# A change to a kernel

A Trainium2 kernel in Tile. Each change is traced through the code before it is run; then its result is given, and at the end why.

## The inputs

From the reference program:

~~~python
D_MODEL = 1024
BATCH = 1
SEQ = 2048
DEPTH = 1
EXPAND = 2
D_MIX = EXPAND * D_MODEL
D_CONV = D_MIX // 2
D_LRU = D_MIX - D_CONV
N_CONV_HEADS = 8
N_LRU_HEADS = 16
LRU_HEAD_DIM = D_LRU // N_LRU_HEADS
SHORT_CONV_WIDTH = 3
LRU_CONV_WIDTH = 4
RG_LRU_C = 8.0
RMS_EPS = 1e-6
IN_COLS = 4 * D_CONV + 2 * D_LRU
kernel_name = "hymba_shortconv_rglru_hybrid"
_drawn_inputs = setup_inputs
def setup_inputs(seed: int = 0) -> dict:
    key = jax.random.key(seed)
    ks = jax.random.split(key, 16)
    f32 = jnp.float32
    x = jax.random.normal(ks[0], (BATCH, SEQ, D_MODEL), f32)
    ln_g = 1.0 + 0.02 * jax.random.normal(ks[1], (D_MODEL,), f32)
    w_in = jax.random.normal(ks[2], (D_MODEL, IN_COLS), f32) * D_MODEL ** -0.5
    conv_w = jax.random.normal(ks[3], (SHORT_CONV_WIDTH, D_CONV), f32) * SHORT_CONV_WIDTH ** -0.5
    lru_conv_w = jax.random.normal(ks[4], (LRU_CONV_WIDTH, D_LRU), f32) * LRU_CONV_WIDTH ** -0.5
    lru_conv_b = 0.02 * jax.random.normal(ks[5], (D_LRU,), f32)
    w_a = jax.random.normal(ks[6], (N_LRU_HEADS, LRU_HEAD_DIM, LRU_HEAD_DIM), f32) * LRU_HEAD_DIM ** -0.5
    b_a = 0.02 * jax.random.normal(ks[7], (D_LRU,), f32)
    w_i = jax.random.normal(ks[8], (N_LRU_HEADS, LRU_HEAD_DIM, LRU_HEAD_DIM), f32) * LRU_HEAD_DIM ** -0.5
    b_i = 0.02 * jax.random.normal(ks[9], (D_LRU,), f32)
    a_init = jax.random.uniform(ks[10], (D_LRU,), f32, minval=0.9, maxval=0.999)
    lam = jnp.log(a_init) - jnp.log1p(-a_init)
    conv_out_g = 1.0 + 0.02 * jax.random.normal(ks[11], (D_CONV,), f32)
    lru_out_g = 1.0 + 0.02 * jax.random.normal(ks[12], (D_LRU,), f32)
    w_out = jax.random.normal(ks[13], (D_MIX, D_MODEL), f32) * D_MIX ** -0.5
    final_g = 1.0 + 0.02 * jax.random.normal(ks[14], (D_MODEL,), f32)
    return {"x": x, "ln_g": ln_g, "w_in": w_in, "conv_w": conv_w,
            "lru_conv_w": lru_conv_w, "lru_conv_b": lru_conv_b,
            "w_a": w_a, "b_a": b_a, "w_i": w_i, "b_i": b_i, "lam": lam,
            "conv_out_g": conv_out_g, "lru_out_g": lru_out_g,
            "w_out": w_out, "final_g": final_g}
def setup_inputs(seed=0):
    import zlib
    import numpy as np
    out = dict(_drawn_inputs(seed))
    spreads = {}
    factors = {'ln_g': 2.87,
     'b_a': 8.0,
     'b_i': 8.0,
     'conv_out_g': 32.34,
     'lru_out_g': 32.691,
     'final_g': 8.26,
     'lru_conv_b': 3.058}
    for name, (base, spread) in spreads.items():
        noise = np.random.default_rng([zlib.crc32(name.encode()), seed]).standard_normal(out[name].shape)
        drawn = base * np.exp(spread * noise) if base else spread * noise
        out[name] = __import__('jax').numpy.asarray(drawn.astype(out[name].dtype))
    for name, factor in factors.items():
        out[name] = (out[name] * factor).astype(out[name].dtype)
    return out
~~~

## The kernel

This version passes the check below. Parts that the changes do not touch are left out, as marked.

~~~python
from contextlib import ExitStack
import numpy as np
import concourse.bass as bass
import concourse.bacc as bacc
import concourse.tile as tile
from concourse import mybir
from concourse.bass_utils import run_bass_kernel_spmd
from concourse.masks import make_identity
from concourse._compat import with_exitstack
F32 = mybir.dt.float32
F32R = mybir.dt.float32r
AF = mybir.ActivationFunctionType
ALU = mybir.AluOpType
P = 128
D = 1024
S = 2048
C = 512
NC = S // C
NB = C // P
KT = D // P
EPS = 1e-6
PE = mybir.EngineType.PE
R = 64
LN_G, CW, LW, LB, BA, BI, CG, LG = 0, 8, 32, 64, 72, 80, 88, 96
NPAR = 104
GB, GC, GX, GG, GLX, GLG = 0, 8, 16, 24, 32, 40
@with_exitstack
def hymba_kernel(ctx: ExitStack, tc: tile.TileContext, x, xt, w_in, par, lamc, w_gate, w_out, final_g, out):
    nc = tc.nc
    tp_ = ctx.enter_context(tc.tile_pool(name="tset", bufs=1))
    sp = ctx.enter_context(tc.tile_pool(name="sset", bufs=7))
    rawp = ctx.enter_context(tc.tile_pool(name="rawp", bufs=8))
    work = ctx.enter_context(tc.tile_pool(name="work", bufs=1))
    const = ctx.enter_context(tc.tile_pool(name="const", bufs=1))
    small = ctx.enter_context(tc.tile_pool(name="small", bufs=1))
    psu = ctx.enter_context(tc.tile_pool(name="psu", bufs=5, space=bass.MemoryType.PSUM))
    pss = ctx.enter_context(tc.tile_pool(name="pss", bufs=2, space=bass.MemoryType.PSUM))
    psn = ctx.enter_context(tc.tile_pool(name="psn", bufs=1, space=bass.MemoryType.PSUM))
    dram = ctx.enter_context(tc.tile_pool(name="dram", bufs=1, space=bass.MemoryType.DRAM))
    yd = [dram.tile([NB, P, 2 * KT, P], F32, name=f"yd{c}") for c in range(NC)]
    rsd = [dram.tile([NB, 3 * KT, P], F32, name=f"rsd{c}") for c in range(NC)]
    rsx = [dram.tile([NB, P], F32, name=f"rsx{c}") for c in range(2)]
    xnd = [dram.tile([KT, P, C], F32, name=f"xnd{c}") for c in range(2)]
    sd = [dram.tile([7, P, 2, C], F32, name=f"sd{n}") for n in range(3 * KT)]
    od = [dram.tile([P, D], F32, name=f"od{b}") for b in range(S // P)]
    def wt(tag, name, n=2 * C, dt=F32, bufs=1):
        return work.tile([P, n], dt, tag=tag, bufs=bufs, name=name)
    IG, O2, HL = 2, 2, 4
    def piece(name):
        return rawp.tile([P, C], F32, tag="raw", name=name)
    def aux(name):
        return small.tile([P, C], F32, tag="aux", bufs=4, name=name)
    xtags = [("ig", IG), ("ig", IG), ("t", 1), ("r", 1), ("o2", O2), ("o2", O2), ("u", 1)]
# ... lines 54 to 57 left out
    pt = const.tile([P, NPAR], F32, name="pt")
    nc.scalar.dma_start(pt, par)
    ident = const.tile([P, P], F32, name="ident")
    make_identity(nc, ident)
    eps = const.tile([P, 1], F32, name="eps")
    nc.vector.memset(eps, EPS)
    warm = const.tile([P, 1], F32, name="warm")
    nc.scalar.activation(out=warm, in_=eps, func=AF.Sqrt)
    sel = const.tile([P, 3 * R], F32R, name="sel")
    nc.gpsimd.memset(sel.bitcast(F32), 0.0)
    nc.gpsimd.memset(sel.bitcast(F32)[:, R:R + 1], 1.0)
    nc.gpsimd.memset(sel.bitcast(F32)[:64, 2 * R:2 * R + 1], 1.0)
    nc.gpsimd.memset(sel.bitcast(F32)[64:, 2 * R + KT:2 * R + KT + 1], 1.0)
    inv_hd = const.tile([R, 1], F32, name="inv_hd")
# ... lines 72 to 74 left out
    hx = const.tile([P, KT, 4], F32, name="hx")
    hp = const.tile([P, KT, 2], F32, name="hp")
    hl = const.tile([P, KT], F32, name="hl")
    klam = const.tile([P, KT], F32, name="klam")
    nklam = const.tile([P, KT], F32, name="nklam")
    def make_klam():
        lam = small.tile([P, KT], F32, tag="lam", name="lam")
        nc.sync.dma_start(lam, lamc)
        w = [small.tile([P, KT], F32, tag=f"kl{j}", name="kl") for j in range(4)]
        neg, s, s2, acc = w
        nc.vector.tensor_scalar(out=neg, in0=lam, scalar1=-1.0, scalar2=None, op0=ALU.mult)
        nc.vector.tensor_tensor(out=s, in0=lam, in1=neg, op=ALU.min)
        nc.scalar.activation(out=s, in_=s, func=AF.Exp)
        nc.vector.tensor_scalar(out=acc, in0=s, scalar1=2.0, scalar2=None, op0=ALU.add)
        nc.vector.reciprocal(out=acc, in_=acc)
        nc.vector.tensor_tensor(out=s, in0=s, in1=acc, op=ALU.mult)
        nc.vector.tensor_tensor(out=s2, in0=s, in1=s, op=ALU.mult)
        nc.vector.tensor_scalar(out=acc, in0=s2, scalar1=1.0 / 15, scalar2=1.0 / 13,
                                op0=ALU.mult, op1=ALU.add)
        for k in (11, 9, 7, 5, 3):
            nc.vector.tensor_tensor(out=acc, in0=acc, in1=s2, op=ALU.mult)
            nc.vector.tensor_scalar(out=acc, in0=acc, scalar1=1.0 / k, scalar2=None, op0=ALU.add)
        nc.vector.tensor_tensor(out=acc, in0=acc, in1=s2, op=ALU.mult)
        nc.vector.tensor_tensor(out=acc, in0=acc, in1=s, op=ALU.mult)
        nc.vector.tensor_tensor(out=acc, in0=acc, in1=s, op=ALU.add)
        nc.vector.tensor_scalar(out=neg, in0=neg, scalar1=0.0, scalar2=None, op0=ALU.max)
        nc.vector.scalar_tensor_tensor(out=acc, in0=acc, scalar=2.0, in1=neg,
                                       op0=ALU.mult, op1=ALU.add)
        nc.vector.tensor_scalar(out=nklam, in0=acc, scalar1=4.0, scalar2=None, op0=ALU.mult)
        nc.vector.tensor_scalar(out=klam, in0=acc, scalar1=-8.0, scalar2=None, op0=ALU.mult)
    due = []
    def at(slots, *fs):
        if slots == 0:
            for f in fs:
                f()
        else:
            due.append([slots, fs])
    def tick():
        for item in due:
            item[0] -= 1
        now = [item for item in due if item[0] <= 0]
        due[:] = [item for item in due if item[0] > 0]
        for item in now:
            for f in item[1]:
                f()
    def tt(out, a, b, op, eng=None):
        (eng or nc.vector).tensor_tensor(out=out, in0=a, in1=b, op=op)
    def low(v, hl, eng=None):
        tt(hl[1], v, hl[0].bitcast(F32), ALU.subtract, eng)
    def s_tile(dst, i):
        t = sp.tile([P, 2, C], F32R, tag="s", name="s")
        dst[i] = (t[:, 0, :], t[:, 1, :])
        return t
    def s_plan(n, r, dst):
        a11, a12, a21, a22 = r
        t, tiles = {}, {}
        def add(i):
            if i == 2:
                t[2] = aux("s1")
                tt(t[2], a21, a22, ALU.add)
            elif i == 1:
                t[1] = aux("s2")
                tt(t[1], t[2], a11, ALU.subtract)
            elif i == 3:
                tt(a21, a11, a21, ALU.subtract)
            else:
                tt(t[1], a12, t[1], ALU.subtract)
        def val(i):
            return {0: a11, 1: t.get(1), 2: t.get(2), 3: a21, 4: a12, 5: t.get(1), 6: a22}[i]
        def hi(i):
            tiles[i] = s_tile(dst, i)
            nc.scalar.copy(dst[i][0], val(i))
        def lo(i, eng=None):
            low(val(i), dst[i], eng)
            if 0 < n < 3 * KT:
                at(2 if eng else 1, lambda: nc.sync.dma_start(sd[n][i], tiles[i].bitcast(F32)))
        def hi6():
            nc.scalar.copy(dst[6][0], val(6))
        g = nc.gpsimd
        return [lambda: (add(2), add(1)),
                lambda: (hi(0), lo(0, g), add(3)),
                lambda: hi(1),
# ... lines 157 to 161 left out
                else (lambda: (hi(6), lo(6, g), lo(5)))]
    def s_loads(n, dst):
        def one(i):
            tile_ = s_tile(dst, i)
            nc.sync.dma_start(tile_.bitcast(F32), sd[n - 3 * KT][i])
        return [lambda: None] + [lambda i=i: one(i) for i in ORDER]
    ORDER = (0, 1, 3, 2, 4, 5, 6)
    LAST = (0, 1, 3, 2, 4, 6, 5)
    def t_tile(dst, i, j):
        hi = tp_.tile([P, C], F32R, tag=f"th{i}{j}", name="th")
        lo = tp_.tile([P, C], F32R, tag=f"tl{i}{j}", name="tl")
        return hi, lo
    class TPrep:
        def __init__(self, j, r, dst):
            self.j, self.r, self.dst, self.t = j, r, dst, {}
        def add(self, i):
            b11, b12, b21, b22 = (self.r.get(n) for n in range(4))
            t = self.t
            if i == 2:
                t[2] = aux("t1")
                tt(t[2], b12, b11, ALU.subtract)
            elif i == 1:
                t[1] = aux("t2")
                tt(t[1], b22, t[2], ALU.subtract)
            elif i == 3:
                tt(b12, b22, b12, ALU.subtract)
            else:
                tt(t[1], b21, t[1], ALU.subtract)
        def whole(self):
            b11, b12, b21, b22 = (self.r[n] for n in range(4))
            self.t = {1: b22, 2: b11}
            g = nc.gpsimd
            self.hi(0)
            self.hi(5)
            self.hi(4)
            self.lo(0)
            self.lo(5, g)
            self.lo(4, g)
            tt(b11, b12, b11, ALU.subtract)
            tt(b12, b22, b12, ALU.subtract)
            self.hi(3)
            self.hi(2)
            tt(b22, b22, b11, ALU.subtract)
            self.lo(2, g)
            self.lo(3)
            self.hi(1)
            tt(b21, b21, b22, ALU.subtract)
            self.lo(1)
            self.t[6] = b21
            self.dst[6, self.j] = hl = t_tile(self.dst, 6, self.j)
            nc.scalar.copy(hl[0], b21)
            low(b21, hl, g)
        def val(self, i):
            b11, b12, b21, b22 = (self.r.get(n) for n in range(4))
            return {0: b11, 1: self.t.get(1), 2: self.t.get(2), 3: b12, 4: b21, 5: b22,
                    6: self.t.get(1)}[i]
        def hi(self, i):
            self.dst[i, self.j] = hl = t_tile(self.dst, i, self.j)
            nc.scalar.copy(hl[0], self.val(i))
        def lo(self, i, eng=None):
            low(self.val(i), self.dst[i, self.j], eng)
    steps = [(kind, h, k) for h in range(2) for k in range(KT) for kind in "lab"]
    steps += [("o", ph, m) for ph in range(2) for m in range(KT)]
    cols = {"l": (GLX, GLG), "a": (GC, GX), "b": (GB, GG)}
    def set_of(n):
        kind, h, _ = steps[n]
        return h + (2 if kind == "o" else 0)
    def opens(n):
        return n > 0 and set_of(n) != set_of(n - 1)
    def load_s(n, d=2):
        kind, h, k = steps[n]
        r = [piece("raw") for _ in range(4)]
        r[1], r[2] = r[2], r[1]
        if kind != "o":
            for i in range(2):
                for q in range(2):
                    nc.sync.dma_start(r[2 * i + q], w_in[cols[kind][i] + k, q])
            return r
        for i in range(2):
            c, b = divmod(2 * k + i, NB)
            assert c < 2 or normed
            zr = None
            if n >= 6 * KT + 1:
                zr = wt(("u", "r")[i], "zr")
            for q in range(2):
                zz = r[2 * i + q].rearrange("p (k t) -> p k t", k=NB)
                zq = piece("zr") if zr is None else zr[:, q * C:(q + 1) * C]
                k0 = (1 - h) * KT + q * NB
                nc.sync.dma_start(zz, yd[c][b, :, k0:k0 + NB, :])
                zq = zq.rearrange("p (k t) -> p k t", k=NB)
                if h == 1:
                    nc.sync.dma_start(zq, rsd[c][b:b + 1, k0:k0 + NB, :].broadcast_to((P, NB, P)))
                else:
                    nc.sync.dma_start(zq[:64], rsd[c][b:b + 1, k0:k0 + NB, :].broadcast_to((64, NB, P)))
                    k0 += KT
                    nc.sync.dma_start(zq[64:], rsd[c][b:b + 1, k0:k0 + NB, :].broadcast_to((64, NB, P)))
                at(max(d + i, 1), lambda zz=zz, zq=zq: tt(zz, zz, zq, ALU.mult))
        return r
    def load_t(s, j, r, only=range(4)):
        for n in only:
            i, q = ((0, 0), (0, 1), (1, 1), (1, 0))[n]
            kt = j + i * NB
            if s == 1:
                src = xnd[q][kt]
            else:
                k = kt + (3 - s) * KT
                src = w_out[k * P:(k + 1) * P, q * C:(q + 1) * C]
            r[2 * i + q] = piece("traw")
            nc.sync.dma_start(r[2 * i + q], src)
    def rstd(rs, ss):
        nc.scalar.activation(out=rs, in_=ss, func=AF.Sqrt, scale=1.0 / D, bias=eps)
        nc.vector.reciprocal(out=rs, in_=rs)
    def norm_rows(b):
        junk = sp.tile([P, D], F32, tag="s", name="junk")
        ss = small.tile([P, 1], F32, tag="ss", bufs=4, name="ss")
        rs = small.tile([P, 1], F32, tag="rs", bufs=4, name="rs")
        nc.scalar.activation(out=junk, in_=x0[b], func=AF.Square, accum_out=ss)
        rstd(rs, ss)
        nc.vector.tensor_scalar(out=x0[b], in0=x0[b], scalar1=rs, scalar2=0.0,
                                op0=ALU.mult, op1=ALU.add)
    tpn = [0]
    def turn(c, kt, dst):
        pool, tag = ((pss, "s"), (psu, "u"))[tpn[0] % 2]
        tp = pool.tile([P, C], F32, tag=tag, name="tp")
        for b in range(NB):
            nc.tensor.transpose(tp[:, b * P:(b + 1) * P], x0[c * NB + b][:, kt * P:(kt + 1) * P], ident)
        g = pt[:, LN_G + kt:LN_G + kt + 1]
        if tpn[0] % 2:
            nc.scalar.activation(out=dst, in_=tp, func=AF.Copy, scale=g)
        else:
            nc.vector.tensor_scalar(out=dst, in0=tp, scalar1=g, scalar2=None, op0=ALU.mult)
        tpn[0] += 1
    def second_half():
        rs = [small.tile([P, NB], F32, tag="rs4", bufs=2, name="rs4") for _ in range(2)]
        def rows(c, b, ss):
            t = wt("hl", "xrow", bufs=HL)
            r0 = ((2 + c) * NB + b) * P
            nc.sync.dma_start(t, x[r0:r0 + P, :])
            at(3, lambda: nc.scalar.activation(out=t, in_=t, func=AF.Square, accum_out=ss[:, b:b + 1]))
        def root(c, ss):
            nc.scalar.activation(out=rs[c], in_=ss, func=AF.Sqrt, scale=1.0 / D, bias=eps)
            at(1, lambda: nc.vector.reciprocal(out=rs[c], in_=rs[c]))
            at(2, lambda: nc.sync.dma_start(rsx[c].rearrange("b p -> p b"), rs[c]))
        def cols(c, kt):
            t2 = wt("hl", "xcol", bufs=HL)
            rb, t = t2[:, 0:C], t2[:, C:2 * C]
            nc.sync.dma_start(rb.rearrange("p (b q) -> p b q", b=NB),
                              rsx[c].rearrange("(o b) p -> o b p", o=1).broadcast_to((P, NB, P)))
            nc.sync.dma_start(t, xt[kt * P:(kt + 1) * P, (2 + c) * C:(3 + c) * C])
            at(3, lambda: nc.vector.scalar_tensor_tensor(
                out=t, in0=t, scalar=pt[:, LN_G + kt:LN_G + kt + 1], in1=rb,
                op0=ALU.mult, op1=ALU.mult))
            at(4, lambda: nc.sync.dma_start(xnd[c][kt], t))
        free = [21 * k + s for k in range(KT) for s in (2, 15, 17, 20) if 21 * k + s > 14]
        ss = [small.tile([P, NB], F32, tag="ss4", bufs=2, name="ss4") for _ in range(2)]
        for c in range(2):
            for b in range(NB):
                at(free.pop(0) - 7, lambda c=c, b=b: rows(c, b, ss[c]))
            at(free[0] - 7, lambda c=c: root(c, ss[c]))
        for c in range(2):
            for kt in range(KT):
                at(free.pop(1) - 7, lambda c=c, kt=kt: cols(c, kt))
    norm_ps = [None, 0]
    normed = []
# ... lines 326 to 335 left out
    def head_sums(h, qh, ql, col, row):
        if norm_ps[1] == 0:
            norm_ps[0] = psn.tile([P, C], F32, tag="norm", name="norm_ps")[:R]
        for i in range(2):
            s0 = col - (32 * i + row)
            for q in (qh, ql):
                nc.tensor.matmul(norm_ps[0], sel[:, s0:s0 + R], q[:, i * C:(i + 1) * C],
                                 start=norm_ps[1] == 0, stop=norm_ps[1] == 8 * KT - 1)
                norm_ps[1] += 1
        if norm_ps[1] == 8 * KT:
            norm_ps[1] = 0
            at(1, lambda: head_norms(h))
    def finish(d0, h, kt, y, sil, gain, col, row):
        v = {}
        def f1():
            nc.vector.scalar_tensor_tensor(out=sil, in0=y, scalar=gain, in1=sil,
                                           op0=ALU.mult, op1=ALU.mult)
        def store():
            for i in range(2):
                nc.sync.dma_start(yd[2 * h + i][:, :, kt, :].rearrange("b p t -> p b t"),
                                  sil[:, i * C:(i + 1) * C].rearrange("p (b t) -> p b t", b=NB))
        def f2():
            nc.scalar.activation(out=y, in_=y, func=AF.Square)
            v["qh"] = wt("hl", "qh", dt=F32R, bufs=HL)
            nc.scalar.copy(v["qh"], y)
        def f3():
            v["ql"] = wt("hl", "ql", dt=F32R, bufs=HL)
            tt(v["ql"], y, v["qh"].bitcast(F32), ALU.subtract)
        at(d0, f1)
        at(d0 + 1, store)
        at(d0 + 2, f2)
        at(d0 + 3, f3)
        at(d0 + 6, lambda: head_sums(h, v["qh"], v["ql"], col, row))
    def silu(g):
        sg = [None]
        def f1():
            sg[0] = wt("ig", "sg", bufs=IG)
            nc.scalar.activation(out=sg[0], in_=g, func=AF.Sigmoid)
        at(2, f1)
        at(4, lambda: tt(g, g, sg[0], ALU.mult, nc.gpsimd))
    def load_gate_w(k):
        bd = aux("bd")[:, 0:2 * P].rearrange("p (h m) -> p h m", h=2)
        bh = small.tile([P, 2, P], F32R, tag="bh", name="bh")
        bl = small.tile([P, 2, P], F32R, tag="bl", name="bl")
        nc.sync.dma_start(bd, w_gate[k])
        def part():
            nc.gpsimd.tensor_scalar(out=bh, in0=bd, scalar1=1.0, scalar2=0.0, op0=ALU.mult, op1=ALU.add)
            nc.gpsimd.tensor_tensor(out=bl, in0=bd, in1=bh.bitcast(F32), op=ALU.subtract)
        at(3, part)
        return bh, bl
    LO, HI = slice(0, 64), slice(64, P)
    N2 = 2 * C
    def lru(h, k):
        o1 = wt("o1", "xl", n=N2 + 4)
        g = wt("o2", "gl", bufs=O2)
        if h == 0:
            nc.gpsimd.memset(o1[:, 0:4], 0.0)
# ... lines 393 to 400 left out
        def cj(j):
            nc.vector.scalar_tensor_tensor(out=v["u"], in0=o1[:, 1 + j:1 + j + N2], scalar=lw[j],
                                           in1=v["u"], op0=ALU.mult, op1=ALU.add)
        def keep():
            if h == 0:
                nc.scalar.copy(hx[:, k, :], o1[:, N2:N2 + 4])
        def sth():
            v["st"] = st = [wt("hl", "st", dt=F32R, bufs=HL) for _ in range(2)]
            for j, hi in enumerate((LO, HI)):
                nc.scalar.copy(st[j][hi], v["u"][hi])
        def stl():
            st = v["st"]
            for j, (hi, lo) in enumerate(((LO, HI), (HI, LO))):
                tt(st[j][lo], v["u"][hi], st[j][hi].bitcast(F32), ALU.subtract)
        def gates(i):
            sl = slice(i * C, (i + 1) * C)
            if i == 0:
                v["r"], v["i"] = wt("r", "r"), wt("ig", "i", bufs=IG)
            v["ps"] = ps = []
            for j in range(2):
                ps.append(pss.tile([P, C], F32, tag="s", name="gate"))
                for n in range(2):
                    nc.tensor.matmul(ps[j], v["gw"][n][:, j, :], v["st"][j][:, sl],
                                     start=(n == 0), stop=(n == 1))
        def sigs(i):
            sl = slice(i * C, (i + 1) * C)
            for j, (hi, lo) in enumerate(((LO, HI), (HI, LO))):
                for g_, src, bias in ((v["r"], hi, BA), (v["i"], lo, BI)):
                    nc.scalar.activation(out=g_[hi, sl], in_=v["ps"][j][src], func=AF.Sigmoid,
                                         bias=pt[src, bias + k:bias + k + 1])
        def s0():
            tt(v["u"], v["i"], v["u"], ALU.mult)
        def s1():
            v["T"] = wt("ig", "T", bufs=IG)
            nc.scalar.activation(out=v["T"], in_=v["r"], func=AF.Tanh, scale=nklam[:, k:k + 1])
            nc.scalar.activation(out=v["r"], in_=v["r"], func=AF.Exp, scale=klam[:, k:k + 1])
        def s2():
            nc.scalar.activation(out=v["T"], in_=v["T"], func=AF.Sqrt)
        def s3():
            nc.vector.scalar_tensor_tensor(out=v["u"], in0=v["r"], scalar=1.0, in1=v["u"],
                                           op0=ALU.add, op1=ALU.mult)
        def s4():
            tt(v["u"], v["T"], v["u"], ALU.mult)
        def s5():
            r = v["r"]
            init = 0.0 if h == 0 else hl[:, k:k + 1]
            nc.vector.tensor_tensor_scan(out=r, data0=r, data1=v["u"], initial=init,
                                         op0=ALU.mult, op1=ALU.add)
            if h == 0:
                nc.vector.tensor_copy(hl[:, k:k + 1], r[:, N2 - 1:N2])
        def gw():
            v["gw"] = load_gate_w(k)
        def put(which, bank, other):
            dst = {11: o1[:, 4:4 + C], 12: o1[:, 4 + C:4 + N2], 21: g[:, 0:C], 22: g[:, C:N2]}[which]
            combine(dst, bank, other)
            if which == 12:
                at(1, c0)
                at(2, lambda: cj(1), lambda: cj(2), keep, gw)
                at(3, lambda: cj(3))
                at(5, sth)
                at(6, stl)
                at(8, lambda: gates(0))
                at(9, lambda: sigs(0), lambda: gates(1))
                at(10, lambda: sigs(1))
                at(11, s1, s0)
                at(12, s2, s3)
                at(13, s4)
                at(14, s5)
                at(15, lambda: finish(0, h, KT + k, v["r"], g, pt[:, LG + k:LG + k + 1], 2 * R, KT + k))
            if which == 21:
                silu(g)
        return put
    def combine(dst, bank, other):
        if other is None:
            nc.scalar.copy(dst, bank)
        else:
            tt(dst, bank, other, ALU.add)
    tcur = {}
    def conv_a(h, k):
        p = wt("o1", "p", n=N2 + 4)
        xx = {}
# ... lines 482 to 492 left out
        def keep():
            if h == 0:
                nc.scalar.copy(hp[:, k, :], p[:, 2 + N2:4 + N2])
        def put(which, bank, other):
            if which in (11, 12):
                combine(p[:, 4:4 + C] if which == 11 else p[:, 4 + C:4 + N2], bank, other)
            else:
                xx[which] = aux("xx")
                combine(xx[which], bank, other)
            if which == 12:
                at(1, lambda: tt(p[:, 4 + C:4 + N2], p[:, 4 + C:4 + N2], xx[22], ALU.mult))
            if which == 21:
                tt(p[:, 4:4 + C], p[:, 4:4 + C], xx[21], ALU.mult)
                at(1, m1)
                at(2, lambda: mj(1), lambda: mj(2), keep)
        return put
    def conv_b(h, k):
        g = wt("o2", "gb", bufs=O2)
        def put(which, bank, other):
            t = tcur["t"]
            if which == 11:
                tt(other, bank, other, ALU.add)
                tt(t[:, 0:C], other, t[:, 0:C], ALU.mult)
            elif which == 12 and other is None:
                tt(t[:, C:N2], bank, t[:, C:N2], ALU.mult)
            elif which == 12:
                tt(other, bank, other, ALU.add)
                tt(t[:, C:N2], other, t[:, C:N2], ALU.mult)
            else:
                combine(g[:, 0:C] if which == 21 else g[:, C:N2], bank, other)
            if which == 21:
                silu(g)
                finish(6, h, k, t, g, pt[:, CG + k:CG + k + 1], R, k)
        return put
    fg = [None]
    def outp(ph, m):
        ob = [wt("o2", "ob", bufs=O2) for _ in range(2)]
        xr = {}
# ... lines 531 to 539 left out
        last = ph == 1 and m == KT - 1
        def fin(i):
            tb = 2 * m + i
            if ph == 0:
                at(1, lambda: tt(xr[i], xr[i], ob[i], ALU.add, nc.gpsimd))
                at(2, lambda: nc.sync.dma_start(od[tb], xr[i]))
                return
            ss = small.tile([P, 2], F32, tag="ss", bufs=4, name="ss")
            rs = small.tile([P, 1], F32, tag="rs", bufs=4, name="rs")
            def f1():
                nc.scalar.activation(out=xr[i], in_=ob[i], func=AF.Square, accum_out=rs)
                nc.scalar.activation(out=rs, in_=rs, func=AF.Sqrt, scale=1.0 / D, bias=eps)
            def f2():
                nc.vector.reciprocal(out=rs, in_=rs)
                nc.vector.scalar_tensor_tensor(out=ob[i], in0=ob[i], scalar=rs, in1=fg[0],
                                               op0=ALU.mult, op1=ALU.mult)
                nc.sync.dma_start(out[tb * P:(tb + 1) * P, :], ob[i])
# ... lines 557 to 569 left out
            if last:
                tt(ob[i], ob[i], xr[i], ALU.add)
                f1()
                f2()
                return
            at(1, lambda: tt(ob[i], ob[i], xr[i], ALU.add, nc.gpsimd))
            at(3, f1)
            at(4, f2)
        def put(which, bank, other):
            i, d = which // 10 - 1, which % 10 - 1
            ds_ = slice(d * C, (d + 1) * C)
            if last and i == 1 and d == 0:
                tt(xr[i][:, ds_], xr[i][:, ds_], other, ALU.add)
                combine(ob[i][:, ds_], bank, xr[i][:, ds_])
            else:
                combine(ob[i][:, ds_], bank, other)
                if last and i == 1:
                    tt(ob[i][:, ds_], ob[i][:, ds_], xr[i][:, ds_], ALU.add)
            if which == 12:
                fin(0)
            if which == 21:
                fin(1)
        return put
    def mm(bank, S_, T_, i, j, start, stop, more=False, k=None):
        sh, sl = S_[i]
        th, tl = T_[i if k is None else k, j]
        js = slice(j * P, (j + 1) * P)
        for n, (a, b) in enumerate(((sh, th), (sh, tl), (sl, th))):
            nc.tensor.matmul(bank, a[:, js], b, start=start and n == 0, stop=stop and n == 2,
                             skip_group_check=more)
    def bank(s=False):
        if s:
            return pss.tile([P, C], F32, tag="s", name="bank")
        return psu.tile([P, C], F32, tag="u", name="bank")
    def sm(tag):
        return small.tile([P, C], F32, tag=tag, name=tag)
    N = len(steps)
    T = {}
# ... lines 608 to 610 left out
    def load_next(n, d=2):
        if n < N:
            Sn[n] = {}
            back = set_of(n) == 1 and n > 3 * KT
            plan[n] = s_loads(n, Sn[n]) if back else s_plan(n, load_s(n, d), Sn[n])
    def prep(n, s):
        if n < N:
            plan[n][s]()
    ENG = mybir.EngineType
    g = nc.gpsimd
    with tc.manual_schedule(engines={ENG.PE, ENG.Activation, ENG.DVE, ENG.Pool}):
        wr = load_s(0)
        for b in range(NB, 2 * NB):
            nc.sync.dma_start(x0[b], x[b * P:(b + 1) * P, :])
        load_next(1)
        for b in range(NB):
            norm_rows(b)
        S0, A = {}, {}
        for i in range(4):
            s_tile(S0, i)
            nc.scalar.copy(S0[i][0], wr[i])
            low(wr[i], S0[i], g)
        tr = [{} for _ in range(NB)]
        Tp = [TPrep(j, tr[j], T) for j in range(NB)]
        raw0 = [wt("hl", "traw", bufs=HL) for _ in range(NB)]
        for j in range(NB):
            for i in range(2):
                tr[j][2 * i] = raw0[j][:, i * C:(i + 1) * C]
                turn(0, j + i * NB, tr[j][2 * i])
            for i in (0, 4):
                Tp[j].hi(i)
            norm_rows(NB + j)
            Tp[j].lo(0)
            Tp[j].lo(4, g)
        c11, c21 = bank(), bank()
        for j in range(NB):
            for q, (cc, aa) in enumerate(((c11, 0), (c21, 2))):
                mm(cc, S0, T, aa, j, j == 0, False, k=0)
                mm(cc, S0, T, aa + 1, j, False, j == NB - 1, k=4)
            both = wt(*xtags[j][:1], "traw", bufs=xtags[j][1])
            for i in range(2):
                tr[j][2 * i + 1] = both[:, i * C:(i + 1) * C]
                turn(1, j + i * NB, tr[j][2 * i + 1])
            B12 = T[3, j] = t_tile(T, 3, j)
            nc.scalar.copy(B12[0], tr[j][1])
            low(tr[j][1], B12)
            Tp[j].hi(5)
            Tp[j].lo(5, g)
        put = lru(0, 0)
        put(11, c11, None)
        put(21, c21, None)
        prep(1, 0)
        prep(1, 1)
        c12, c22 = bank(), bank()
        for j in range(NB):
            for q, (cc, aa) in enumerate(((c12, 0), (c22, 2))):
                mm(cc, S0, T, aa, j, j == 0, False, k=3)
                mm(cc, S0, T, aa + 1, j, False, j == NB - 1, k=5)
        for j in range(NB):
            b11, b12, b21, b22 = (tr[j][n] for n in range(4))
            tt(b11, b12, b11, ALU.subtract)
            tt(b12, b22, b12, ALU.subtract)
            tt(b22, b22, b11, ALU.subtract)
            T[1, j] = t_tile(T, 1, j)
            nc.scalar.copy(T[1, j][0], b22)
            tt(b21, b21, b22, ALU.subtract)
            low(b22, T[1, j], g if j % 2 else None)
        prep(1, 2)
        prep(1, 3)
        for s in range(4, 6):
            prep(1, s)
        put(22, c22, None)
        put(12, c12, None)
        for i, src, e in ((3, 1, 0), (2, 0, 1), (6, 2, 0)):
            for j in range(NB):
                T[i, j] = t_tile(T, i, j)
                nc.scalar.copy(T[i, j][0], tr[j][src])
                low(tr[j][src], T[i, j], g if j % 2 == e else None)
        load_next(2)
        second_half()
        at(2, make_klam)
        pend = None
        for n in range(1, N):
            kind, h, k = steps[n]
            S_ = Sn[n]
            jm = set_of(n) != set_of(n - 1)
            last = n + 1 == N
            new = not last and set_of(n + 1) != set_of(n)
# ... lines 699 to 741 left out
            for s in range(8 if new or last else 7):
# ... lines 743 to 759 left out
                if new:
                    if s in (0, 3):
                        load_t(set_of(n + 1), 0, Tp[0].r, (2 + s // 3,))
                    if s in (3, 6, 7):
                        load_t(set_of(n + 1), 1, Tp[1].r, ((3, 6, 7).index(s),))
                    if s == 1:
                        Tp[0].hi(0)
                        Tp[0].lo(0, g)
                    elif s == 2:
                        for q in (2, 1, 3):
                            Tp[0].add(q)
                    elif s == 3:
                        Tp[0].hi(1)
# ... lines 773 to 775 left out
                    elif s == 5:
                        Tp[0].hi(2)
                        Tp[0].lo(3)
                        Tp[0].add(6)
                    elif s == 6:
                        Tp[0].hi(4)
                        Tp[0].lo(4, g)
                        Tp[0].lo(2)
                    elif s == 7:
                        Tp[0].hi(6)
                        Tp[0].lo(6, g)
                if s == 1:
                    if pend is not None:
                        S6, B, put0, u20 = pend
                        for j in range(NB):
# ... lines 791 to 816 left out
            if new:
                T = T2
# ... lines 819 to 822 left out
_OUT_SHAPE = (1, S, D)
# ... lines 824 to 826 left out
def kernel(**inputs):
# ... lines 828 to 850 left out
    for name, v in host.items():
        v = np.ascontiguousarray(v)
        arrays[f"in_{name}_dram"] = v
        args.append(nc.dram_tensor(f"in_{name}_dram", v.shape, mybir.dt.from_np(v.dtype),
                                   kind="ExternalInput").ap())
    args.append(nc.dram_tensor("out_0_dram", (S, D), F32, kind="ExternalOutput").ap())
# ... lines 857 to 861 left out
~~~

## The check

Each version is built for the chip and then run in the instruction-level simulator with its race detector on. The run must end, and the outputs must be finite and agree with the reference within bounds. A version can fail by a data race, a semaphore race, a deadlock, NaN or inf, wrong values, a read of memory that it has not written, or a refusal by the build. The simulator fills memory that was never written with NaN and refuses most reads of bytes that still belong to an earlier tile. Tile gives a tile its slot at its first write; tiles of one tag take their slots in the order in which the code first writes them, while other ready work may be reordered; a deadlock over slots is found when the kernel is built.

## Change 1, to the kernel above

~~~diff
--- before.py
+++ after.py
@@ -62,7 +62,9 @@
     eps = const.tile([P, 1], F32, name="eps")
     nc.vector.memset(eps, EPS)
     warm = const.tile([P, 1], F32, name="warm")
-    nc.scalar.activation(out=warm, in_=eps, func=AF.Sqrt)
+    nc.scalar.activation(out=warm, in_=eps, func=AF.Exp)
+    lam = const.tile([P, KT], F32, name="lam")
+    nc.scalar.dma_start(lam, lamc)
     sel = const.tile([P, 3 * R], F32R, name="sel")
     nc.gpsimd.memset(sel.bitcast(F32), 0.0)
     nc.gpsimd.memset(sel.bitcast(F32)[:, R:R + 1], 1.0)
@@ -78,13 +80,12 @@
     klam = const.tile([P, KT], F32, name="klam")
     nklam = const.tile([P, KT], F32, name="nklam")
     def make_klam():
-        lam = small.tile([P, KT], F32, tag="lam", name="lam")
-        nc.sync.dma_start(lam, lamc)
         w = [small.tile([P, KT], F32, tag=f"kl{j}", name="kl") for j in range(4)]
         neg, s, s2, acc = w
         nc.vector.tensor_scalar(out=neg, in0=lam, scalar1=-1.0, scalar2=None, op0=ALU.mult)
         nc.vector.tensor_tensor(out=s, in0=lam, in1=neg, op=ALU.min)
         nc.scalar.activation(out=s, in_=s, func=AF.Exp)
+        nc.scalar.activation(out=warm, in_=eps, func=AF.Sqrt)
         nc.vector.tensor_scalar(out=acc, in0=s, scalar1=2.0, scalar2=None, op0=ALU.add)
         nc.vector.reciprocal(out=acc, in_=acc)
         nc.vector.tensor_tensor(out=s, in0=s, in1=acc, op=ALU.mult)
@@ -146,11 +147,11 @@
             nc.scalar.copy(dst[i][0], val(i))
         def lo(i, eng=None):
             low(val(i), dst[i], eng)
-            if 0 < n < 3 * KT:
+            if PLAIN <= n < 3 * KT:
                 at(2 if eng else 1, lambda: nc.sync.dma_start(sd[n][i], tiles[i].bitcast(F32)))
         def hi6():
             nc.scalar.copy(dst[6][0], val(6))
-        g = nc.gpsimd
+        g = nc.gpsimd if n < 3 * KT else None
         return [lambda: (add(2), add(1)),
                 lambda: (hi(0), lo(0, g), add(3)),
                 lambda: hi(1),
@@ -165,6 +166,7 @@
             tile_ = s_tile(dst, i)
             nc.sync.dma_start(tile_.bitcast(F32), sd[n - 3 * KT][i])
         return [lambda: None] + [lambda i=i: one(i) for i in ORDER]
+    PLAIN = 3
     ORDER = (0, 1, 3, 2, 4, 5, 6)
     LAST = (0, 1, 3, 2, 4, 6, 5)
     def t_tile(dst, i, j):
@@ -189,37 +191,33 @@
                 tt(t[1], b21, t[1], ALU.subtract)
         def whole(self):
             b11, b12, b21, b22 = (self.r[n] for n in range(4))
-            self.t = {1: b22, 2: b11}
-            g = nc.gpsimd
-            self.hi(0)
-            self.hi(5)
-            self.hi(4)
+            self.t = {1: b22, 2: b11, 6: b21}
+            for i in (0, 5, 4):
+                self.hi(i)
             self.lo(0)
-            self.lo(5, g)
-            self.lo(4, g)
             tt(b11, b12, b11, ALU.subtract)
+            self.lo(5)
             tt(b12, b22, b12, ALU.subtract)
+            self.hi(2)
             self.hi(3)
-            self.hi(2)
             tt(b22, b22, b11, ALU.subtract)
-            self.lo(2, g)
+            self.hi(1)
+            self.lo(4)
+            self.lo(1)
+            tt(b21, b21, b22, ALU.subtract)
+            self.hi(6, b21)
             self.lo(3)
-            self.hi(1)
-            tt(b21, b21, b22, ALU.subtract)
-            self.lo(1)
-            self.t[6] = b21
-            self.dst[6, self.j] = hl = t_tile(self.dst, 6, self.j)
-            nc.scalar.copy(hl[0], b21)
-            low(b21, hl, g)
+            self.lo(2)
+            self.lo(6, None, b21)
         def val(self, i):
             b11, b12, b21, b22 = (self.r.get(n) for n in range(4))
             return {0: b11, 1: self.t.get(1), 2: self.t.get(2), 3: b12, 4: b21, 5: b22,
                     6: self.t.get(1)}[i]
-        def hi(self, i):
+        def hi(self, i, v=None):
             self.dst[i, self.j] = hl = t_tile(self.dst, i, self.j)
-            nc.scalar.copy(hl[0], self.val(i))
-        def lo(self, i, eng=None):
-            low(self.val(i), self.dst[i, self.j], eng)
+            nc.scalar.copy(hl[0], self.val(i) if v is None else v)
+        def lo(self, i, eng=None, v=None):
+            low(self.val(i) if v is None else v, self.dst[i, self.j], eng)
     steps = [(kind, h, k) for h in range(2) for k in range(KT) for kind in "lab"]
     steps += [("o", ph, m) for ph in range(2) for m in range(KT)]
     cols = {"l": (GLX, GLG), "a": (GC, GX), "b": (GB, GG)}
@@ -279,18 +277,16 @@
         rstd(rs, ss)
         nc.vector.tensor_scalar(out=x0[b], in0=x0[b], scalar1=rs, scalar2=0.0,
                                 op0=ALU.mult, op1=ALU.add)
-    tpn = [0]
-    def turn(c, kt, dst):
-        pool, tag = ((pss, "s"), (psu, "u"))[tpn[0] % 2]
+    def turn(c, kt, dst, act):
+        pool, tag = ((pss, "s"), (psu, "u"))[act]
         tp = pool.tile([P, C], F32, tag=tag, name="tp")
         for b in range(NB):
             nc.tensor.transpose(tp[:, b * P:(b + 1) * P], x0[c * NB + b][:, kt * P:(kt + 1) * P], ident)
         g = pt[:, LN_G + kt:LN_G + kt + 1]
-        if tpn[0] % 2:
+        if act:
             nc.scalar.activation(out=dst, in_=tp, func=AF.Copy, scale=g)
         else:
             nc.vector.tensor_scalar(out=dst, in0=tp, scalar1=g, scalar2=None, op0=ALU.mult)
-        tpn[0] += 1
     def second_half():
         rs = [small.tile([P, NB], F32, tag="rs4", bufs=2, name="rs4") for _ in range(2)]
         def rows(c, b, ss):
@@ -312,7 +308,7 @@
                 out=t, in0=t, scalar=pt[:, LN_G + kt:LN_G + kt + 1], in1=rb,
                 op0=ALU.mult, op1=ALU.mult))
             at(4, lambda: nc.sync.dma_start(xnd[c][kt], t))
-        free = [21 * k + s for k in range(KT) for s in (2, 15, 17, 20) if 21 * k + s > 14]
+        free = [21 * k + s + 2 for k in range(KT) for s in (2, 15, 17, 20) if 21 * k + s > 20]
         ss = [small.tile([P, NB], F32, tag="ss4", bufs=2, name="ss4") for _ in range(2)]
         for c in range(2):
             for b in range(NB):
@@ -366,13 +362,13 @@
         at(d0 + 2, f2)
         at(d0 + 3, f3)
         at(d0 + 6, lambda: head_sums(h, v["qh"], v["ql"], col, row))
-    def silu(g):
+    def silu(g, late=0):
         sg = [None]
         def f1():
             sg[0] = wt("ig", "sg", bufs=IG)
             nc.scalar.activation(out=sg[0], in_=g, func=AF.Sigmoid)
-        at(2, f1)
-        at(4, lambda: tt(g, g, sg[0], ALU.mult, nc.gpsimd))
+        at(2 + late, f1)
+        at(4 + late, lambda: tt(g, g, sg[0], ALU.mult, nc.gpsimd))
     def load_gate_w(k):
         bd = aux("bd")[:, 0:2 * P].rearrange("p (h m) -> p h m", h=2)
         bh = small.tile([P, 2, P], F32R, tag="bh", name="bh")
@@ -385,7 +381,7 @@
         return bh, bl
     LO, HI = slice(0, 64), slice(64, P)
     N2 = 2 * C
-    def lru(h, k):
+    def lru(h, k, late=0):
         o1 = wt("o1", "xl", n=N2 + 4)
         g = wt("o2", "gl", bufs=O2)
         if h == 0:
@@ -448,6 +444,8 @@
                                          op0=ALU.mult, op1=ALU.add)
             if h == 0:
                 nc.vector.tensor_copy(hl[:, k:k + 1], r[:, N2 - 1:N2])
+        def out_():
+            finish(0, h, KT + k, v["r"], g, pt[:, LG + k:LG + k + 1], 2 * R, KT + k)
         def gw():
             v["gw"] = load_gate_w(k)
         def put(which, bank, other):
@@ -457,18 +455,12 @@
                 at(1, c0)
                 at(2, lambda: cj(1), lambda: cj(2), keep, gw)
                 at(3, lambda: cj(3))
-                at(5, sth)
-                at(6, stl)
-                at(8, lambda: gates(0))
-                at(9, lambda: sigs(0), lambda: gates(1))
-                at(10, lambda: sigs(1))
-                at(11, s1, s0)
-                at(12, s2, s3)
-                at(13, s4)
-                at(14, s5)
-                at(15, lambda: finish(0, h, KT + k, v["r"], g, pt[:, LG + k:LG + k + 1], 2 * R, KT + k))
+                for slots, *fs in ((5, sth), (6, stl), (8, lambda: gates(0)), (9, lambda: sigs(0)),
+                                   (10, lambda: gates(1)), (11, lambda: sigs(1)), (12, s1, s0),
+                                   (13, s2, s3), (14, s4), (15, s5), (16, out_)):
+                    at(slots + late, *fs)
             if which == 21:
-                silu(g)
+                silu(g, late)
         return put
     def combine(dst, bank, other):
         if other is None:
@@ -510,7 +502,9 @@
         g = wt("o2", "gb", bufs=O2)
         def put(which, bank, other):
             t = tcur["t"]
-            if which == 11:
+            if which == 11 and other is None:
+                tt(t[:, 0:C], bank, t[:, 0:C], ALU.mult)
+            elif which == 11:
                 tt(other, bank, other, ALU.add)
                 tt(t[:, 0:C], other, t[:, 0:C], ALU.mult)
             elif which == 12 and other is None:
@@ -541,7 +535,7 @@
         def fin(i):
             tb = 2 * m + i
             if ph == 0:
-                at(1, lambda: tt(xr[i], xr[i], ob[i], ALU.add, nc.gpsimd))
+                at(1, lambda: tt(xr[i], xr[i], ob[i], ALU.add))
                 at(2, lambda: nc.sync.dma_start(od[tb], xr[i]))
                 return
             ss = small.tile([P, 2], F32, tag="ss", bufs=4, name="ss")
@@ -572,7 +566,7 @@
                 f1()
                 f2()
                 return
-            at(1, lambda: tt(ob[i], ob[i], xr[i], ALU.add, nc.gpsimd))
+            at(1, lambda: tt(ob[i], ob[i], xr[i], ALU.add))
             at(3, f1)
             at(4, f2)
         def put(which, bank, other):
@@ -611,7 +605,7 @@
     def load_next(n, d=2):
         if n < N:
             Sn[n] = {}
-            back = set_of(n) == 1 and n > 3 * KT
+            back = set_of(n) == 1 and n >= 3 * KT + PLAIN
             plan[n] = s_loads(n, Sn[n]) if back else s_plan(n, load_s(n, d), Sn[n])
     def prep(n, s):
         if n < N:
@@ -619,78 +613,155 @@
     ENG = mybir.EngineType
     g = nc.gpsimd
     with tc.manual_schedule(engines={ENG.PE, ENG.Activation, ENG.DVE, ENG.Pool}):
-        wr = load_s(0)
+        make_klam()
+        Wr = [load_s(0)]
         for b in range(NB, 2 * NB):
             nc.sync.dma_start(x0[b], x[b * P:(b + 1) * P, :])
-        load_next(1)
+        Wr.append(load_s(1))
         for b in range(NB):
             norm_rows(b)
-        S0, A = {}, {}
-        for i in range(4):
-            s_tile(S0, i)
-            nc.scalar.copy(S0[i][0], wr[i])
-            low(wr[i], S0[i], g)
+        Sp = [{} for _ in range(PLAIN)]
+        def s_hi(m, i, cast=None):
+            s_tile(Sp[m], i)
+            if cast is None:
+                nc.scalar.copy(Sp[m][i][0], Wr[m][i])
+            else:
+                cast(out=Sp[m][i][0], in_=Wr[m][i])
+        def s_lo(m, i, eng=None):
+            low(Wr[m][i], Sp[m][i], eng)
         tr = [{} for _ in range(NB)]
         Tp = [TPrep(j, tr[j], T) for j in range(NB)]
         raw0 = [wt("hl", "traw", bufs=HL) for _ in range(NB)]
-        for j in range(NB):
+        def first(j):
             for i in range(2):
                 tr[j][2 * i] = raw0[j][:, i * C:(i + 1) * C]
-                turn(0, j + i * NB, tr[j][2 * i])
-            for i in (0, 4):
-                Tp[j].hi(i)
-            norm_rows(NB + j)
-            Tp[j].lo(0)
-            Tp[j].lo(4, g)
+                turn(0, j + i * NB, tr[j][2 * i], i)
+        for i in range(3):
+            s_hi(0, i)
+        s_lo(0, 0, g)
+        s_lo(0, 2, g)
+        first(0)
+        s_lo(0, 1)
+        Tp[0].hi(0)
+        s_hi(0, 3)
+        Tp[0].hi(4)
+        Tp[0].lo(0)
+        s_lo(0, 3)
+        Tp[0].lo(4)
         c11, c21 = bank(), bank()
         for j in range(NB):
-            for q, (cc, aa) in enumerate(((c11, 0), (c21, 2))):
-                mm(cc, S0, T, aa, j, j == 0, False, k=0)
-                mm(cc, S0, T, aa + 1, j, False, j == NB - 1, k=4)
-            both = wt(*xtags[j][:1], "traw", bufs=xtags[j][1])
+            if j + 1 < NB:
+                first(j + 1)
+                for i in (0, 4):
+                    Tp[j + 1].hi(i)
+                Tp[j + 1].lo(0)
+                Tp[j + 1].lo(4, g)
+            norm_rows(NB + j)
+            for cc, aa in ((c11, 0), (c21, 2)):
+                mm(cc, Sp[0], T, aa, j, j == 0, False, k=0)
+                mm(cc, Sp[0], T, aa + 1, j, False, j == NB - 1, k=4)
+        def second(j):
+            for n, tag in ((1, "tl6"), (3, "th6")):
+                tr[j][n] = tp_.tile([P, C], F32, tag=f"{tag}{j}", name="traw")
             for i in range(2):
-                tr[j][2 * i + 1] = both[:, i * C:(i + 1) * C]
-                turn(1, j + i * NB, tr[j][2 * i + 1])
+                turn(1, j + i * NB, tr[j][2 * i + 1], i)
             B12 = T[3, j] = t_tile(T, 3, j)
             nc.scalar.copy(B12[0], tr[j][1])
+            Tp[j].hi(5)
             low(tr[j][1], B12)
-            Tp[j].hi(5)
             Tp[j].lo(5, g)
-        put = lru(0, 0)
-        put(11, c11, None)
-        put(21, c21, None)
-        prep(1, 0)
-        prep(1, 1)
+        second(0)
         c12, c22 = bank(), bank()
         for j in range(NB):
-            for q, (cc, aa) in enumerate(((c12, 0), (c22, 2))):
-                mm(cc, S0, T, aa, j, j == 0, False, k=3)
-                mm(cc, S0, T, aa + 1, j, False, j == NB - 1, k=5)
-        for j in range(NB):
-            b11, b12, b21, b22 = (tr[j][n] for n in range(4))
-            tt(b11, b12, b11, ALU.subtract)
-            tt(b12, b22, b12, ALU.subtract)
-            tt(b22, b22, b11, ALU.subtract)
-            T[1, j] = t_tile(T, 1, j)
-            nc.scalar.copy(T[1, j][0], b22)
-            tt(b21, b21, b22, ALU.subtract)
-            low(b22, T[1, j], g if j % 2 else None)
-        prep(1, 2)
-        prep(1, 3)
-        for s in range(4, 6):
-            prep(1, s)
+            if j + 1 < NB:
+                second(j + 1)
+                s_hi(1, j)
+                s_lo(1, j)
+            if j == 2:
+                put = lru(0, 0, 2)
+                put(11, c11, None)
+                put(21, c21, None)
+            for cc, aa in ((c12, 0), (c22, 2)):
+                mm(cc, Sp[0], T, aa, j, j == 0, False, k=3)
+                mm(cc, Sp[0], T, aa + 1, j, False, j == NB - 1, k=5)
+        Wr.append(load_s(2))
         put(22, c22, None)
         put(12, c12, None)
-        for i, src, e in ((3, 1, 0), (2, 0, 1), (6, 2, 0)):
-            for j in range(NB):
+        s_hi(1, 3)
+        s_lo(1, 3)
+        second_half()
+        bits = []
+        def bit(j):
+            b11, b12, b21, b22 = (tr[j][n] for n in range(4))
+            def split(i, v, eng=None):
                 T[i, j] = t_tile(T, i, j)
-                nc.scalar.copy(T[i, j][0], tr[j][src])
-                low(tr[j][src], T[i, j], g if j % 2 == e else None)
-        load_next(2)
-        second_half()
-        at(2, make_klam)
+                nc.scalar.copy(T[i, j][0], v)
+                low(v, T[i, j], eng)
+            return [lambda: tt(b11, b12, b11, ALU.subtract),
+                    lambda: (tt(b12, b22, b12, ALU.subtract), split(2, b11, g)),
+                    lambda: tt(b22, b22, b11, ALU.subtract),
+                    lambda: (split(1, b22), last(j))]
+        t6 = {}
+        def last(j):
+            t6[j] = aux("t6") if j == 3 else sm(("q1", "u2", "rr")[j])
+            tt(t6[j], tr[j][2], tr[j][3], ALU.subtract)
+        for j in range(NB):
+            bits += bit(j)
+        def do_bits(n):
+            for f in bits[:n]:
+                f()
+            del bits[:n]
+        def plain(m, order, after):
+            cc = {}
+            for s, which in enumerate(order):
+                cc[which] = bank()
+                aa, (ku, kl) = (0, 2)[which // 10 - 1], ((0, 4), (3, 5))[which % 10 - 1]
+                for part in range(2):
+                    tick()
+                    after(2 * s + part)
+                    for j in range(NB):
+                        mm(cc[which], Sp[m], T, aa + part, j, part == 0 and j == 0,
+                           part == 1 and j == NB - 1, k=(ku, kl)[part])
+                yield which, cc[which]
+        def after1(s):
+            do_bits(2)
+            if s in (2, 3):
+                s_hi(2, s)
+                s_lo(2, s, g)
+            if s == 5:
+                s_hi(2, 0)
+                s_lo(2, 0)
+            if s == 7:
+                s_hi(2, 1)
+                s_lo(2, 1)
+        put = conv_a(0, 0)
+        kept = {}
+        for which, b in plain(1, (11, 12, 22, 21), after1):
+            if which == 12:
+                kept[12] = b
+            else:
+                put(which, b, None)
+            if which == 22:
+                put(12, kept[12], None)
+        load_next(3)
+        def after2(s):
+            do_bits(2)
+            if s in (1, 2, 3, 4, 6, 7):
+                prep(3, (0, 1, 2, 3, 0, 4, 5)[s - 1])
+            if s >= 4:
+                j = s - 4
+                T[3, j] = t_tile(T, 3, j)
+                nc.scalar.copy(T[3, j][0], tr[j][1])
+                low(tr[j][1], T[3, j])
+                T[6, j] = t_tile(T, 6, j)
+                nc.scalar.copy(T[6, j][0], t6[j])
+                low(t6[j], T[6, j])
+        put = conv_b(0, 0)
+        for which, b in plain(2, (22, 12, 11, 21), after2):
+            put(which, b, None)
+        load_next(4)
         pend = None
-        for n in range(1, N):
+        for n in range(PLAIN, N):
             kind, h, k = steps[n]
             S_ = Sn[n]
             jm = set_of(n) != set_of(n - 1)
@@ -764,7 +835,7 @@
                         load_t(set_of(n + 1), 1, Tp[1].r, ((3, 6, 7).index(s),))
                     if s == 1:
                         Tp[0].hi(0)
-                        Tp[0].lo(0, g)
+                        Tp[0].lo(0)
                     elif s == 2:
                         for q in (2, 1, 3):
                             Tp[0].add(q)
@@ -779,11 +850,11 @@
                         Tp[0].add(6)
                     elif s == 6:
                         Tp[0].hi(4)
-                        Tp[0].lo(4, g)
+                        Tp[0].lo(4)
                         Tp[0].lo(2)
                     elif s == 7:
                         Tp[0].hi(6)
-                        Tp[0].lo(6, g)
+                        Tp[0].lo(6)
                 if s == 1:
                     if pend is not None:
                         S6, B, put0, u20 = pend
~~~

### Trace

**Step 1, the hunks in order.**
- `warm` is filled by Exp. `lam` moves to `const` (32 bytes per partition) with an Activation-queue load.
- `make_klam` loses its load and gains a Sqrt into `warm`.
- `lo` in `s_plan` stores `sd[n]` only for `PLAIN <= n < 24`, and its `g` is None for n >= 24.
- `PLAIN = 3`. `whole` is reordered, with all lows on Vector; `hi` and `lo` take a value.
- `turn` picks its PSUM pool by argument. The `free` list shifts.
- `silu` and `lru` take `late`; the gate slots are spread out.
- `conv_b` accepts 11 without a partner. Two Pool adds in `fin` go to Vector.
- `load_next` regenerates S for steps 24 to 26.
- The prologue is rewritten: steps 0, 1, 2 as plain products. The main loop starts at 3, and four lows leave Pool.

**Step 2, klam.** Is `lam` written before its first read? `nc.scalar.dma_start(lam, lamc)` precedes `make_klam()`, and Tile orders the read behind the load. `warm` is rewritten from `eps`, memset earlier. `nklam` and `klam` are first read in `s1`, at tick 14. Closed.

**Step 3, sd.** Which stores and loads pair? `back` holds for n >= 27, reading `sd[n - 24]`, so from `sd[3]`; the stores begin at n = 3. Steps 24 to 26 call `s_plan(n, load_s(n, d), ...)`, with `cols[kind][i] + k` independent of h, so the same weights come back. `PLAIN` is assigned before either closure is called. The pairing is exact.

**Step 4, `whole`.** Does any split read a changed operand? `lo(0)` precedes b11's change. `hi(5)` and `lo(5)` precede b22's change. `hi(4)` and `lo(4)` precede b21's. Indices 2, 3 and 1 are split after b11, b12 and b22 respectively reach their final value. `hi(6, b21)` and `lo(6, None, b21)` follow the last subtraction. The values equal the former ones. The call site of `whole` is left out; index 6 is still requested last on Activation, as it was.

**Step 5, plain product algebra.** For 11: aa = 0, pair (0, 4), giving A11·B11 + A12·B21. For 12: pair (3, 5), giving A11·B12 + A12·B22, provided `T[3]` still holds the original B12. For 21: aa = 2 with (0, 4); for 22: aa = 2 with (3, 5). All are correct. The start flag is set only at part 0, j 0, the stop at part 1, j 3, and each product has its own `psu` tile.

**Step 6, is T[3] replaced too soon?** Plain 2 runs 22 (s = 0, 1), 12 (s = 2, 3), 11 (4, 5), 21 (6, 7). `T[3, j] = t_tile(T, 3, j)` runs at s = 4 + j. The last matmuls with the old `T[3]` are at s = 2. The new tile waits for their release, and those matmuls stand earlier on PE. Closed by `if s >= 4`.

**Step 7, the borrowed tags.** `tr[j][1]` sits in `tl6j`, `tr[j][3]` in `th6j`, one slot each, later taken by `T[6, j]`. The 16 entries of `bits` go two per call over the eight calls of `after1`, so every subtraction and every `last(j)` is issued before plain 2. At s = 4 + j the copy and low of `tr[j][1]` into `T[3, j]` come first; then `T[6, j][0]` takes `th6j`, whose last reader was `last(j)`, and the low takes `tl6j`. All readers precede in code. `t6` equals b21 − (b22 − (b12 − b11)), the index 6 value. No cycle.

**Step 8, S slots (7).** Sp[0] holds 4 and Sp[1] 0 to 2 make 7; norm junk tiles come before these and are released. `s_hi(1, 3)` follows every matmul of Sp[0]. In plain 1, Sp[2] gets tiles 2 and 3 (6 live), then tile 0 at s = 5 and tile 1 at s = 7; Sp[1][0] and [1] ended at s = 2 and 3. In plain 2, Sp[2] tiles end at s = 4, 5, 6, 7 while step 3 claims five tiles. Some allocation may precede its releasing matmul in code, so could Activation block PE? Those matmuls need T 0, 4 and Sp[2], already issued, and a `psu` slot, of which the plain products leave several. PE advances, so the wait ends. The middle of `s_plan` is left out; the index tuple gives plans 0, 1, 2, 3 at s = 1 to 4 and 4, 5 at s = 6, 7.

**Step 9, raw slots (8).** Steps 0 and 1 take 8. `load_s(2)` follows all splits of step 0; `load_s(3)` those of step 1; `load_s(4)` those of step 2, finished in `after1`. Fine.

**Step 10, `o1`, one slot.** `lru(0, 0)` reads `xl` through `cj(3)` at tick 3, yet `put(11, ...)` of `conv_a` writes `p` after tick 2. Can that lock? The Activation copy waits for `cj(3)`, which is on Vector. Ahead of `cj(3)` on Vector are four or so bits and `cj(1)`, `cj(2)`; those that need Activation, such as `low(b22, T[1, 0])`, need work issued there before `put(11)`. `keep` is at tick 2, also before it. If the unseen part of `conv_a` has a Pool memset, Pool waits likewise and Vector needs nothing later from Pool before `cj(3)`. It resolves.

**Step 11, other work tags.** `st` is claimed at tick 7; by then bits of j 0, 1, 2 are issued, freeing three `hl` slots. `ig` holds `sg` (ticks 4 to 6), then `i` and `T` at tick 14, two slots. `r` is claimed at tick 11 and read until tick 21. `t` is set by `m1`, from plain 2's first tick; `conv_b` first looks up `tcur["t"]` in `put(22)` after tick 10 and computes on it in `put(12)` after tick 12. The lru gate `g` and conv gate fill the two `o2` slots; the first is stored at tick 19, before step 3 is combined. `lru` is called after `second(3)`, so all transposes of x0 are already issued.

**Step 12, aux (4).** `bd` (ticks 2 to 5), `xx[22]`, `xx[21]`, `t6[3]`, then `s1` and `s2` at tick 10. At most three or four are live together.

**Step 13, PSUM.** `c11`, `c21`, `c12`, `c22` and one turn tile fill the five `psu` slots; the first two are drained at j == 2. Gates and sigs alternate 8, 9, 10, 11, so `v["ps"]` is read before `gates(1)` replaces it, and the two `pss` slots return through Activation.

**Step 14, second half.** `free` has 28 entries, 24 are popped. Plain steps take 16 ticks where the loop took 14, hence `+ 2`. The last column store falls near tick 148; step 23, which opens set 1, starts at 157. `xnd` is written before it is loaded. `rows` now starts at tick 18, after `raw0` is gone.

**Step 15, Pool to Vector.** The adds and lows moved use SBUF operands, legal on Vector. At s == 7 `lo(6)` waits for the old T[6, 0] as the Activation copy beside it already must. The order of that slot's matmuls is left out; nothing printed makes them need a later Vector instruction.

**Step 16, weighing.** No printed line yields a fault. `q1`, `u2` and `rr` are tags whose other uses are left out; if they were new, 6 KiB would be added and the space total cannot be formed. The riskiest new access is `T[6, j]` over `tr[j][1]` and `tr[j][3]`, closed by the eight `do_bits(2)` calls and the order inside `after2`. The remaining doubt is a slot cycle in unseen code. The forecast is that the version will pass.

Verdict before the run: it passes the check (chance of passing: 77 in 100).

### Result

The version read memory that it had not written, or went out of bounds.

~~~text
RuntimeError: Attempt to read data for sbuf tensor ss4_596 (id: 122) accessed memory that's partially uninitialized
~~~

## Trying a fix

The message names `ss4`, the [P, NB] tile of row sums in `second_half`, as partially uninitialized at a read. With the changed `free` list the entries begin 25, 38, 40, 43, 46. `rows` for c = 0 is due at ticks 18, 31, 33, 36, and its Square with `accum_out=ss[:, b:b + 1]` three ticks later, the last at 39. `at(free[0] - 7, ...)` puts `root` at 46 - 7 = 39 too. That entry is older in `due`, so `tick` issues the Sqrt before the write of column 3. For c = 1 both meet at 60. Before, they stood at 29 and 19, and at 50 and 47. The new filter `> 20` set it off. A repair has to put `root` after the last Square; moving it alone leaves every row and column load in place.

~~~diff
--- before.py
+++ after.py
@@ -314,5 +314,5 @@
             for b in range(NB):
                 at(free.pop(0) - 7, lambda c=c, b=b: rows(c, b, ss[c]))
-            at(free[0] - 7, lambda c=c: root(c, ss[c]))
+            at(free[0] - 6, lambda c=c: root(c, ss[c]))
         for c in range(2):
             for kt in range(KT):
~~~

`root` now comes at ticks 40 and 61, after the Squares at 39 and 60, so all four columns are written first. Its `rsx` stores follow at 42 and 63, while the first `cols` call is at 73, so no reader is overtaken. No tile or byte is added. The build had already got through its slot check. What remains is a value or race fault later in the run, mainly in steps 24 to 26 and unseen lines; a pass is likely. Chance of passing: 86 in 100.

The patched version passed the check.

The run confirms the cause and that no second fault was hidden behind it in this check; the patched version was not run on a chip. The patch cures the fault at both chunks and gives up no part of the change; only `root` and its store come a tick later. One number is wrong: "at 50 and 47" should read 50 and 40, since the fourth `rows` ran at 44 − 7 = 37.

## Why change 1 failed

The rule is that Tile orders conflicting accesses in the order the program is traced in, and the printed `tick` runs due items in the order they were appended. A read traced before its write gets no wait for that write. In the passing kernel the list itself protected these lines: its gaps after the fourth and eighth entries, 23 to 36 and 44 to 57, were far wider than the nested delay.

A chip would take stale bytes as the sum of squares, so 128 rows in each of the two 512-row chunks of the second half would be scaled wrongly (not run).

The trace in hindsight. Step 14 went wrong. It counted `free` ("28 entries, 24 are popped"), checked `rows`' first tick and the last `xnd` store, and never computed `root`'s tick against the fourth Square. It was assumed that shifting the list keeps the order of its users. Writing out the first nine entries shows the gap after the fourth fall from 13 to 3, exactly the 3 of `at(3, ...)`. Step 16 therefore named the wrong risk; the patched version passed with every access over the borrowed tags as the trace had judged it.

Step 14 also says that step 23 opens set 1. `set_of` changes at step 24, where `opens` holds, and the printed loads of step 23 only prepare that set; the tick of 157 is that of step 23, so nothing rests on the slip.

Step 8 is also inexact: "norm junk tiles come before these" holds only for the first four. `norm_rows(NB + j)` runs after Sp[0] has claimed its four slots, so those junk tiles share the remaining three of seven with nothing yet of Sp[1]; its conclusion stands. Step 1 miscounts as well: beside those in `whole`, the diff moves three lows off Pool in the main loop (`Tp[0].lo(0)`, `lo(4)` and `lo(6)`), not four; nothing rests on it.

To carry over. When a change shifts or filters a list of scheduled ticks, write out the entries and compare each consumer's tick with its producer's tick plus nested delay; on a tie, the item queued first runs first.
